# FFN unit pipeline: a fourth combined pair per unit, a new item order, and weight sums formed by accumulating DMAs

A Trainium2 kernel in Tile, reviewed for correctness before it was run.

## The reference

~~~python
import jax, jax.numpy as jnp
from jax import lax
import numpy as np
D_MODEL = 2048
BATCH = 1
SEQ = 256
DEPTH = 2
SSM_EXPAND = 2
D_INNER = SSM_EXPAND * D_MODEL
SSM_HEAD_DIM = 64
SSM_HEADS = D_INNER // SSM_HEAD_DIM
SSM_GROUPS = 8
SSM_STATE = 128
CONV_WIDTH = 4
CHUNK = 256
GN = SSM_GROUPS * SSM_STATE
CONV_DIM = D_INNER + 2 * GN
IN_PROJ_DIM = D_INNER + CONV_DIM + SSM_HEADS
N_Q_HEADS = 32
N_KV_HEADS = 4
HEAD_DIM = 64
WINDOW = 128
BLOCK = 128
KV_DIM = N_KV_HEADS * HEAD_DIM
D_FF = -(-8 * D_MODEL // (3 * 256)) * 256
N_A_LAYERS = DEPTH // 2
N_B_LAYERS = DEPTH - N_A_LAYERS
EPS = 1e-6
kernel_name = "yoco_ssd_swa_sink_alibi_sandwich"
def rmsnorm(x, w):
    xf = x.astype(jnp.float32)
    xf = xf * lax.rsqrt(jnp.mean(xf * xf, axis=-1, keepdims=True) + EPS)
    return (xf * w.astype(jnp.float32)).astype(x.dtype)
def causal_depthwise_conv(u, w, b):
    out = lax.conv_general_dilated(
        u, w[:, None, :].astype(u.dtype), window_strides=(1,),
        padding=[(CONV_WIDTH - 1, 0)],
        dimension_numbers=("NWC", "WIO", "NWC"),
        feature_group_count=u.shape[-1])
    return out + b.astype(u.dtype)
def ssd_chunked_scan(x, dt, A, Bm, Cm):
    b, L = x.shape[0], x.shape[1]
    R = SSM_HEADS // SSM_GROUPS
    pad = (-L) % CHUNK
    n_chunks = (L + pad) // CHUNK
    def to_chunks(t):
        t = jnp.pad(t.astype(jnp.float32), [(0, 0), (0, pad)] + [(0, 0)] * (t.ndim - 2))
        t = t.reshape((b, n_chunks, CHUNK) + t.shape[2:])
        return jnp.moveaxis(t, 1, 0)
    xc = to_chunks(x.reshape(b, L, SSM_GROUPS, R, SSM_HEAD_DIM))
    dtc = to_chunks(dt.reshape(b, L, SSM_GROUPS, R))
    Bc = to_chunks(Bm)
    Cc = to_chunks(Cm)
    A_gr = A.astype(jnp.float32).reshape(SSM_GROUPS, R)
    causal = jnp.tril(jnp.ones((CHUNK, CHUNK), dtype=bool))
    def step(state, inp):
        xq, dtq, Bq, Cq = inp
        cum = jnp.moveaxis(jnp.cumsum(dtq * A_gr, axis=1), 1, -1)
        seg = cum[..., :, None] - cum[..., None, :]
        decay = jnp.where(causal, jnp.exp(jnp.where(causal, seg, 0.0)), 0.0)
        xdt = xq * dtq[..., None]
        cb = jnp.einsum("bign,bjgn->bgij", Cq, Bq)
        y_diag = jnp.einsum("bgij,bgrij,bjgrp->bigrp", cb, decay, xdt)
        y_off = jnp.einsum("bign,bgrpn,bgri->bigrp", Cq, state, jnp.exp(cum))
        decay_to_end = jnp.exp(cum[..., -1:] - cum)
        new_state = (state * jnp.exp(cum[..., -1])[..., None, None]
                     + jnp.einsum("bjgn,bgrj,bjgrp->bgrpn", Bq, decay_to_end, xdt))
        return new_state, y_diag + y_off
    state0 = jnp.zeros((b, SSM_GROUPS, R, SSM_HEAD_DIM, SSM_STATE), jnp.float32)
    _, y = lax.scan(step, state0, (xc, dtc, Bc, Cc))
    y = jnp.moveaxis(y, 0, 1).reshape(b, n_chunks * CHUNK, SSM_HEADS, SSM_HEAD_DIM)
    return y[:, :L]
def mamba2_mixer(u, w_in, conv_w, conv_b, dt_bias, A_log, D_skip, norm_w, w_out):
    b, L, _ = u.shape
    proj = u @ w_in
    z, xBC, dt_raw = jnp.split(proj, [D_INNER, D_INNER + CONV_DIM], axis=-1)
    xBC = jax.nn.silu(causal_depthwise_conv(xBC, conv_w, conv_b))
    xs, Bm, Cm = jnp.split(xBC, [D_INNER, D_INNER + GN], axis=-1)
    dt = jax.nn.softplus(dt_raw.astype(jnp.float32) + dt_bias.astype(jnp.float32))
    A = -jnp.exp(A_log.astype(jnp.float32))
    xh = xs.reshape(b, L, SSM_HEADS, SSM_HEAD_DIM)
    y = ssd_chunked_scan(xh, dt, A,
                         Bm.reshape(b, L, SSM_GROUPS, SSM_STATE),
                         Cm.reshape(b, L, SSM_GROUPS, SSM_STATE))
    y = y + D_skip.astype(jnp.float32)[:, None] * xh.astype(jnp.float32)
    y = y.reshape(b, L, D_INNER) * jax.nn.silu(z.astype(jnp.float32))
    yg = y.reshape(b, L, SSM_GROUPS, D_INNER // SSM_GROUPS)
    yg = yg * lax.rsqrt(jnp.mean(yg * yg, axis=-1, keepdims=True) + EPS)
    y = (yg.reshape(b, L, D_INNER) * norm_w.astype(jnp.float32)).astype(u.dtype)
    return y @ w_out
def shared_kv(h, kv_norm_w, w_kv):
    b, L, _ = h.shape
    kv = rmsnorm(h, kv_norm_w) @ w_kv
    k, v = jnp.split(kv, 2, axis=-1)
    return (k.reshape(b, L, N_KV_HEADS, HEAD_DIM), v.reshape(b, L, N_KV_HEADS, HEAD_DIM))
def alibi_slopes():
    h = jnp.arange(1, N_Q_HEADS + 1, dtype=jnp.float32)
    return jnp.exp2(-8.0 * h / N_Q_HEADS)
def sliding_window_sink_attention(u, w_q, k, v, sinks, w_o):
    b, L, _ = u.shape
    R = N_Q_HEADS // N_KV_HEADS
    pad = (-L) % BLOCK
    nb = (L + pad) // BLOCK
    def to_blocks(t):
        t = jnp.pad(t, [(0, 0), (0, pad)] + [(0, 0)] * (t.ndim - 2))
        return t.reshape((b, nb, BLOCK) + t.shape[2:])
    def with_prev(t):
        prev = jnp.concatenate([jnp.zeros_like(t[:, :1]), t[:, :-1]], axis=1)
        return jnp.concatenate([prev, t], axis=2)
    q = (u @ w_q).reshape(b, L, N_KV_HEADS, R, HEAD_DIM)
    qb = to_blocks(q).astype(jnp.float32)
    kw = with_prev(to_blocks(k)).astype(jnp.float32)
    vw = with_prev(to_blocks(v)).astype(jnp.float32)
    scores = jnp.einsum("bnqkrd,bnskd->bnkrqs", qb, kw) * (HEAD_DIM ** -0.5)
    qi = jnp.arange(BLOCK)[:, None]
    sj = jnp.arange(2 * BLOCK)[None, :]
    dist = (BLOCK + qi - sj).astype(jnp.float32)
    key_pos = (jnp.arange(nb)[:, None, None] - 1) * BLOCK + sj[None]
    valid = (dist >= 0) & (dist < WINDOW) & (key_pos >= 0)
    slopes = alibi_slopes().reshape(N_KV_HEADS, R, 1, 1)
    logits = scores - slopes * dist
    logits = jnp.where(valid[None, :, None, None], logits, -jnp.inf)
    sink = sinks.astype(jnp.float32).reshape(1, 1, N_KV_HEADS, R, 1, 1)
    m = jnp.maximum(jnp.max(logits, axis=-1, keepdims=True), sink)
    p = jnp.exp(logits - m)
    denom = jnp.sum(p, axis=-1, keepdims=True) + jnp.exp(sink - m)
    probs = p / denom
    out = jnp.einsum("bnkrqs,bnskd->bnqkrd", probs, vw)
    out = out.reshape(b, nb * BLOCK, N_Q_HEADS * HEAD_DIM)[:, :L].astype(u.dtype)
    return out @ w_o
def swiglu(u, w_gate, w_up, w_down):
    return (jax.nn.silu(u @ w_gate) * (u @ w_up)) @ w_down
def setup_inputs(seed: int = 0) -> dict:
    key = jax.random.key(seed)
    ks = jax.random.split(key, 20)
    f32 = jnp.float32
    nA, nB = N_A_LAYERS, N_B_LAYERS
    def normal(k, shape, scale):
        return jax.random.normal(k, shape, f32) * scale
    x = jax.random.normal(ks[0], (BATCH, SEQ, D_MODEL), f32)
    norm_w = 1.0 + normal(ks[1], (DEPTH, 4, D_MODEL), 0.02)
    ssm_w_in = normal(ks[2], (nA, D_MODEL, IN_PROJ_DIM), D_MODEL ** -0.5)
    ssm_conv_w = normal(ks[3], (nA, CONV_WIDTH, CONV_DIM), CONV_WIDTH ** -0.5)
    ssm_conv_b = normal(ks[4], (nA, CONV_DIM), 0.01)
    dt0 = jnp.exp(jax.random.uniform(ks[5], (nA, SSM_HEADS), f32, np.log(1e-3), np.log(1e-1)))
    ssm_dt_bias = dt0 + jnp.log(-jnp.expm1(-dt0))
    ssm_A_log = jnp.log(jax.random.uniform(ks[6], (nA, SSM_HEADS), f32, 1.0, 16.0))
    ssm_D = 1.0 + normal(ks[7], (nA, SSM_HEADS), 0.02)
    ssm_norm_w = 1.0 + normal(ks[8], (nA, D_INNER), 0.02)
    ssm_w_out = normal(ks[9], (nA, D_INNER, D_MODEL), D_INNER ** -0.5)
    kv_norm_w = 1.0 + normal(ks[10], (D_MODEL,), 0.02)
    w_kv = normal(ks[11], (D_MODEL, 2 * KV_DIM), D_MODEL ** -0.5)
    attn_w_q = normal(ks[12], (nB, D_MODEL, N_Q_HEADS * HEAD_DIM), D_MODEL ** -0.5)
    attn_sinks = normal(ks[13], (nB, N_Q_HEADS), 0.5)
    attn_w_o = normal(ks[14], (nB, N_Q_HEADS * HEAD_DIM, D_MODEL), (N_Q_HEADS * HEAD_DIM) ** -0.5)
    ffn_w_gate = normal(ks[15], (DEPTH, D_MODEL, D_FF), D_MODEL ** -0.5)
    ffn_w_up = normal(ks[16], (DEPTH, D_MODEL, D_FF), D_MODEL ** -0.5)
    ffn_w_down = normal(ks[17], (DEPTH, D_FF, D_MODEL), D_FF ** -0.5)
    return {"x": x, "norm_w": norm_w,
            "ssm_w_in": ssm_w_in, "ssm_conv_w": ssm_conv_w, "ssm_conv_b": ssm_conv_b,
            "ssm_dt_bias": ssm_dt_bias, "ssm_A_log": ssm_A_log, "ssm_D": ssm_D,
            "ssm_norm_w": ssm_norm_w, "ssm_w_out": ssm_w_out,
            "kv_norm_w": kv_norm_w, "w_kv": w_kv,
            "attn_w_q": attn_w_q, "attn_sinks": attn_sinks, "attn_w_o": attn_w_o,
            "ffn_w_gate": ffn_w_gate, "ffn_w_up": ffn_w_up, "ffn_w_down": ffn_w_down}
def reference(x, norm_w, ssm_w_in, ssm_conv_w, ssm_conv_b, ssm_dt_bias, ssm_A_log, ssm_D,
              ssm_norm_w, ssm_w_out, kv_norm_w, w_kv, attn_w_q, attn_sinks, attn_w_o,
              ffn_w_gate, ffn_w_up, ffn_w_down):
    h = x
    k_shared, v_shared = None, None
    for layer in range(DEPTH):
        g = norm_w[layer]
        if layer < N_A_LAYERS:
            i = layer
            mix = mamba2_mixer(rmsnorm(h, g[0]), ssm_w_in[i], ssm_conv_w[i], ssm_conv_b[i],
                               ssm_dt_bias[i], ssm_A_log[i], ssm_D[i], ssm_norm_w[i], ssm_w_out[i])
        else:
            if layer == N_A_LAYERS:
                k_shared, v_shared = shared_kv(h, kv_norm_w, w_kv)
            j = layer - N_A_LAYERS
            mix = sliding_window_sink_attention(rmsnorm(h, g[0]), attn_w_q[j], k_shared, v_shared,
                                                attn_sinks[j], attn_w_o[j])
        h = h + rmsnorm(mix, g[1])
        ffn = swiglu(rmsnorm(h, g[2]), ffn_w_gate[layer], ffn_w_up[layer], ffn_w_down[layer])
        h = h + rmsnorm(ffn, g[3])
    return h
_drawn_inputs = setup_inputs
def setup_inputs(seed=0):
    import zlib
    import numpy as np
    out = dict(_drawn_inputs(seed))
    spreads = {}
    factors = {'ssm_conv_b': 3.985,
     'ssm_D': 4.529,
     'ssm_norm_w': 2.796,
     'kv_norm_w': 4.181,
     'attn_sinks': 6.683}
    for name, (base, spread) in spreads.items():
        noise = np.random.default_rng([zlib.crc32(name.encode()), seed]).standard_normal(out[name].shape)
        drawn = base * np.exp(spread * noise) if base else spread * noise
        out[name] = __import__('jax').numpy.asarray(drawn.astype(out[name].dtype))
    for name, factor in factors.items():
        out[name] = (out[name] * factor).astype(out[name].dtype)
    return out
~~~

## The kernel before

This version passed the check below.

Parts that the change does not touch are left out, as marked.

~~~python
from contextlib import ExitStack
import concourse.bass as bass
import concourse.tile as tile
from concourse import mybir
from concourse.masks import make_identity
from concourse._compat import with_exitstack
F32 = mybir.dt.float32
F32R = mybir.dt.float32r
AF = mybir.ActivationFunctionType
ALU = mybir.AluOpType
AX = mybir.AxisListType
P = 128
T = 256
NT = 2
D = 2048
KD = D // P
DI = 4096
NG = 8
FF = 5632
KF = FF // P
EPS = 1e-6
NH = 64
CW = 512
HW = CW // 2
SUB = 2
RAWB = 5
CVB = 4
SPAIRS = 3
def both(*pairs):
    return [(c, i) for i in pairs for c in "AB"]
def pair_order(kts, npairs, lead, each, last_a):
    rest = range(npairs, kts // SUB)
    a_ = [("A", i) for i in rest]
    b_ = [("B", i) for i in rest]
    n = lead + each * npairs
    na = len(a_) - last_a
    subs = a_[:na] + b_[: n - na]
    seq = subs[:lead]
    for i in range(npairs):
        seq += [("M", i)] + subs[lead + each * i : lead + each * (i + 1)]
    return seq + [("E", 0)] + a_[na:] + b_[n - na :]
UNIT = both(3) + [("M", 0)] + both(4) + [("M", 1)] + both(5) + [("M", 2), ("E", 0)] + both(6, 7)
DOWN = [pair_order(KF, 6, 8, 3, 4), pair_order(KF, 8, 2, 2, 4)]
WOUT = [pair_order(DI // P, 3, 13, 3, 2), pair_order(DI // P, 6, 2, 2, 3)]
class Weights:
    def __init__(self, nc, pool, specs, scaled, raw_ahead=RAWB - 1, cv_ahead=CVB - 1):
        self.nc, self.pool, self.specs, self.scaled = nc, pool, specs, scaled
        self.raw_ahead, self.cv_ahead = raw_ahead, cv_ahead
        self.subs, self.first = [], {}
        for i, (key, ap) in enumerate(specs):
            if isinstance(ap, tuple):
                if ap[0] == "b":
                    for part in ("a", "g", "13", "24"):
                        self.subs.append((i, part, SUB, CW, key + part))
                continue
            a = ap.shape[1]
            n = ap.shape[2]
            per = (SUB * CW) // n
            for s in range(0, a, per):
                self.first.setdefault(key, len(self.subs))
                self.subs.append((i, s, per, n, key))
        self.raw = []
        self.cv = []
        self.pin = lambda ins: ins
        self.pos = 0
    def _load(self, upto):
        while len(self.raw) < min(upto, len(self.specs)):
            key, ap = self.specs[len(self.raw)]
            if isinstance(ap, tuple):
                t = self.pool.tile([P, 2, CW], F32, tag="raw", name="raw", bufs=RAWB)
                for k in range(2):
                    self.nc.sync.dma_start(t[:, k : k + 1, :], ap[1 + k])
            else:
                _, a, n = ap.shape
                t = self.pool.tile([P, a, n], F32, tag="raw", name="raw", bufs=RAWB)
                self.nc.sync.dma_start(t[:], ap)
            self.raw.append(t)
    def _mixed(self, i, part):
        ta, tb = self.raw[i - 1], self.raw[i]
        return {"a": lambda: ta[:], "g": lambda: tb[:, 0:1, :], "13": lambda: self.t13[:],
                "24": lambda: self.t24[:]}[part]()
    def _sums(self, i):
        ta, tb = self.raw[i - 1], self.raw[i]
        t13, t24 = [self.spool.tile([P, 2, CW], F32, tag="t%d" % n, name="t%d" % n) for n in (13, 24)]
        self.t13, self.t24 = t13, t24
        for o, p, q in ((t13[:], ta[:], tb[:, 1:2, :].broadcast_to([P, 2, CW])),
                        (t24[:, 0, :], t13[:, 0, :], ta[:, 1, :]),
                        (t24[:, 1, :], t24[:, 0, :], tb[:, 0, :])):
            self.keep(self.nc.vector.tensor_tensor(o, p, q, ALU.add))
    def _convert(self, upto):
        nc = self.nc
        while len(self.cv) < min(upto, len(self.subs)):
            i, s, per, n, key = self.subs[len(self.cv)]
            self._load(i + 1)
            if isinstance(s, str):
                src = self._mixed(i, s)
                per = src.shape[1]
            else:
                src = self.raw[i][:, s : s + per, :]
            hi = self.pool.tile([P, per, n], F32R, tag="whi", name="whi", bufs=CVB)
            lo = self.pool.tile([P, per, n], F32R, tag="wlo", name="wlo", bufs=CVB)
            if key in self.scaled:
                k0 = per * (len(self.cv) - self.first[key])
                for k in range(per):
                    f = self.scaled[key][:, k0 + k : k0 + k + 1]
                    nc.scalar.activation(hi[:, k, :], src[:, k, :], AF.Copy, scale=f)
                    nc.vector.scalar_tensor_tensor(lo[:, k, :], src[:, k, :], f, hi[:, k, :].bitcast(F32),
                                                   ALU.mult, ALU.subtract)
            else:
                self.pin(nc.scalar.copy(hi[:], src))
                self.pin(nc.vector.tensor_tensor(lo[:], src, hi[:].bitcast(F32), ALU.subtract))
            if s == "g":
                self._sums(i)
            self.cv.append((hi, lo))
    def start(self):
        self._load(1 + self.raw_ahead)
# ... lines 117 to 128 left out
def tile_yoco(ctx: ExitStack, tc: tile.TileContext, a: dict):
# ... lines 130 to 134 left out
    def wap(w, k0, nk, n0, nn):
        return w.rearrange("(kt p) n -> p kt n", p=P)[:, k0 : k0 + nk, n0 : n0 + nn]
    specs = []
    scaled = {}
    def add(key, w, kts, n0, nn=CW):
        nk = SUB * CW // nn
        for k in range(0, kts, nk):
            specs.append((key, wap(w, k, nk, n0, nn)))
    def add2(key, w, kts, n0):
        for i in range(2):
            add("%s_%d" % (key, i), w, kts, n0 + HW * i, HW)
    for half in range(2):
        if half == 0:
            for k in range(0, KD, 4):
                for i in range(2):
                    specs.append(("B0", wap(w_in, k, 4, 8192 + HW * i, HW)))
            specs.append(("dt", wap(w_in, 0, KD, 10240, 64)))
        else:
            add2("B1", w_in, KD, 8192 + CW)
        add2("C%d" % half, w_in, KD, 9216 + CW * half)
# ... lines 155 to 157 left out
    def add_pairs(key, order, *blocks):
        (wa, ca), (wb, cb) = blocks
        for kind, i in order:
            e, o = SUB * i, SUB * i + 1
            if kind == "M":
                specs.append((key + "M", ("a", wap(wa, e, 1, ca, CW), wap(wb, o, 1, cb, CW))))
                specs.append((key + "M", ("b", wap(wa, o, 1, ca, CW), wap(wb, e, 1, cb, CW))))
            elif kind != "E":
                w, c = blocks["AB".index(kind)]
                specs.append((key + kind, wap(w, e, SUB, c, CW)))
    for p in range(2):
        wo = a["ssm_w_out"][0]
        add_pairs("wout_%d" % p, WOUT[p], (wo, 2 * CW * p), (wo, 2 * CW * p + CW))
    def add_ffn(l):
        wg, wu = a["ffn_w_gate"][l], a["ffn_w_up"][l]
        for u in range(FF // CW):
            if u == 0:
                add("gate%d_%d" % (l, u), wg, KD, CW * u)
                add("up%d_%d" % (l, u), wu, KD, CW * u)
                continue
            add_pairs("unit%d_%d" % (l, u), UNIT, (wg, CW * u), (wu, CW * u))
        wd = a["ffn_w_down"][l]
        for p in range(2):
            add_pairs("down%d_%d" % (l, p), DOWN[p], (wd, 2 * CW * p), (wd, 2 * CW * p + CW))
    add_ffn(0)
    add("kv", a["w_kv"], KD, 0)
    for c in range(4):
        add2("q%d" % c, a["attn_w_q"][0], KD, CW * c)
    for c in range(4):
        add("wo%d" % c, a["attn_w_o"][0], KD, CW * c)
    add_ffn(1)
    cpool = ctx.enter_context(tc.tile_pool(name="cpool", bufs=1))
    wpool = ctx.enter_context(tc.tile_pool(name="wpool", bufs=1))
    xtpool = ctx.enter_context(tc.tile_pool(name="xtpool", bufs=1))
    psum = ctx.enter_context(tc.tile_pool(name="psum", bufs=8, space=bass.MemoryType.PSUM))
    dram = ctx.enter_context(tc.tile_pool(name="dram", bufs=1, space=bass.MemoryType.DRAM))
    W = Weights(nc, wpool, specs, scaled)
    W.keep = tc.keep_in_program_order
    def bank():
        return psum.tile([P, CW], F32, tag="bank", name="bank")
    ident = cpool.tile([P, P], F32, tag="ident", name="ident")
    make_identity(nc, ident[:])
    neghalf = cpool.tile([P, 1], F32, tag="neghalf", name="neghalf")
    nc.gpsimd.memset(neghalf[:], -0.5)
    def rstd_of(pool, parts, n):
        ms = pool.tile([P, 1], F32, tag="ms", name="ms", bufs=4)
        if parts.shape[1] > 1:
            nc.vector.tensor_reduce(ms[:], parts, AX.X, ALU.add)
            nc.vector.tensor_scalar(ms[:], ms[:], 1.0 / n, EPS, ALU.mult, ALU.add)
        else:
            nc.vector.tensor_scalar(ms[:], parts, 1.0 / n, EPS, ALU.mult, ALU.add)
        rs = pool.tile([P, 1], F32, tag="rs", name="rs", bufs=4)
        nc.gpsimd.tensor_tensor(rs[:], ms[:], neghalf[:], ALU.pow)
        return rs
    def new_xt(pool=xtpool):
        xx = pool.tile([P, KD, 2, T], F32R, tag="xx", name="xx")
        return xx[:, :, 0, :], xx[:, :, 1, :], xx
# ... lines 215 to 217 left out
    def rstd_last(pool, pre, ss):
        ms = pool.tile([P, 1], F32, tag="ms", name="ms", bufs=4)
        nc.vector.tensor_scalar(ms[:], ss, 1.0 / D, pre, ALU.mult, ALU.add)
        rs = pool.tile([P, 1], F32, tag="rs", name="rs", bufs=4)
        nc.gpsimd.tensor_tensor(rs[:], ms[:], neghalf[:], ALU.pow)
        return rs
    def norm_stats(pool, h, t):
        ss = pool.tile([P, 4], F32, tag="ss", name="ss", bufs=4)
        for c in range(4):
            hs = h[:, t, CW * c : CW * (c + 1)]
            junk = pool.tile([P, CW], mybir.dt.bfloat16, tag="junk", name="junk", bufs=1)
# ... lines 229 to 246 left out
    def load_g(pool, vec, tag):
        g = pool.tile([P, D], F32, tag=tag, name=tag)
        nc.sync.dma_start(g[:], vec.rearrange("(o n) -> o n", o=1).broadcast_to([P, D]))
        return g
    gt = cpool.tile([P, 2, 4, KD], F32, tag="gt", name="gt")
    gkv = cpool.tile([P, KD], F32, tag="gkv", name="gkv")
# ... lines 253 to 255 left out
    ones_pp = cpool.tile([P, P], F32, tag="ones_pp", name="ones_pp")
    nc.gpsimd.memset(ones_pp[:], 1.0)
    def bb_mm(o, wh, wl, xx, kt, kts):
        def both():
            nc.tensor.matmul(o, wh, xx[:, kt, :, :].rearrange("p a t -> p (a t)"), start=(kt == 0),
                             stop=(kt == kts - 1))
        if kt == 0:
            both()
        nc.tensor.matmul(o[:, :T], wl, xx[:, kt, 0, :], start=False, stop=False)
        if kt:
            both()
    def b_form(key, xt, kts, hook=None, pre=None):
        xx = xt[2]
# ... lines 269 to 272 left out
        while k0 < kts:
            if pre is not None and k0:
                pre(k0)
            hi, lo, _, per = W.next(key)
# ... lines 277 to 301 left out
    def a_mm(bk, xh, xl, hi, lo, kk, kt, kts, n0, nn, ts=range(NT)):
        for t in ts:
# ... lines 304 to 310 left out
            nc.tensor.matmul(o, sl, wh, start=False, stop=(kt == kts - 1))
    def mixed_x(x, i, o, tmp):
        y = tmp[:, 0, :].rearrange("p (k t) -> p k t", k=2)
        f = tmp[:, 1, :].rearrange("p (n t) -> p n t", n=4)
# ... lines 315 to 320 left out
    class Pairs:
        OUT = ("p2", "p4", "p3", "u1")
# ... lines 323 to 331 left out
        def mm(self, name, s, wh, wl):
# ... lines 333 to 338 left out
            nc.tensor.matmul(o, s[1], wh, start=False, stop=(n == self.total[name]))
        def raw(self, kt, t):
            ts = slice(P * t, P * (t + 1))
            return self.x[0][:, kt, ts], self.x[1][:, kt, ts]
        def rest(self, kind, i, hi, lo, ts=range(NT)):
            names = ("p2", "p4") if kind == "A" else ("p3", "u1")
            for n in range(SUB):
                for t in ts:
                    self.mm(names[t], self.raw(SUB * i + n, t), hi[:, n, :], lo[:, n, :])
        def item(self, item, terms):
            kind, i = item
            bk, key = self.bk, self.key
            if kind == "M":
                e, o = SUB * i, SUB * i + 1
                fm = [(f[:, 0, :], f[:, 1, :]) for f in (self.forms(i)[:, n] for n in range(4))]
                for part, prods in (("a", (("p1", self.raw(e, 0)), ("p3", fm[0]))),
                                    ("g", (("p2", self.raw(o, 0)),)),
                                    ("13", (("p5", fm[1]), ("p7", fm[3]))),
                                    ("24", (("p6", fm[2]), ("p4", self.raw(o, 1))))):
                    hi, lo, _, _ = W.next(key + "M" + part)
                    for n, (name, sx) in enumerate(prods):
                        self.mm(name, sx, hi[:, n, :], lo[:, n, :])
            elif kind == "E":
                g0, g1, u0, u1 = terms
# ... lines 363 to 366 left out
                nc.vector.tensor_tensor(u1, u0, bk["p7"][:], ALU.subtract)
            else:
                hi, lo, _, _ = W.next(key + kind)
                self.rest(kind, i, hi, lo)
    class Stage:
# ... lines 372 to 376 left out
        def pairs(self, p):
            self.pp = Pairs("%s_%d" % (self.key, p), self.orders[p], self.x, lambda i: self.fx[:, i])
        def step(self, item, todo, terms):
            self.pp.item(item, terms)
            if todo and item[0] in "AB":
                f = todo.pop(0)
                if f is not None:
                    f()
        def head(self, n, todo):
            for item in self.orders[0][:n]:
                self.step(item, todo, None)
            self.n = n
        def out(self, c, t):
            return self.pp.bk[Pairs.OUT[2 * c + t]][:]
        def run(self, mix, dp, close, todo, lag):
            fx = self.fx = xtpool.tile([P, 8, 4, 2, P], F32R, tag="xx", name="fx")
            res = dp.tile([P, 2, NT, CW], F32, tag="res", name="res")
            nfx = 0
            def make(i):
                mixed_x(self.x, i, fx[:, i], dp.tile([P, 2, CW], F32, tag="yf", name="yf"))
            def whole(c, t):
                nc.vector.tensor_tensor(self.out(c, t), self.out(c, t), terms[2 * c + t], ALU.add)
            def keep(c):
                for t in range(NT):
                    mix.squares(self.out(c, t), c, t)
                    mix.post(res[:, c, t, :], self.out(c, t), c)
            for p in range(2):
                order = self.orders[p]
                npairs = sum(kind == "M" for kind, _ in order)
                for i in range(nfx, npairs):
                    todo += [lambda i=i: make(i), None]
                nfx = npairs
                if p:
# ... lines 410 to 412 left out
                for n, item in enumerate(order):
                    if p == 0 and n < self.n:
                        continue
                    if p == 1 and n >= len(order) - lag:
                        held.append((item, W.next(self.pp.key + item[0])))
                        continue
                    if item[0] == "E":
                        if p == 0:
                            terms = [res[:, c, t, :] for c in range(2) for t in range(NT)]
                        else:
                            yf = dp.tile([P, 2, CW], F32, tag="yf", name="terms")
# ... lines 424 to 452 left out
    ipool = tc.tile_pool(name="init", bufs=1, side="right")
# ... lines 454 to 456 left out
    def load_x(c):
        xc = ip.tile([P, NT, CW], F32, tag="x0", name="x0", bufs=4)
# ... lines 459 to 482 left out
    def first_unit(key):
# ... lines 484 to 487 left out
        for c in range(4):
            for i in range(2):
                hi, lo, _, per = W.next(key)
                for part in range(2):
                    for kk in range(per):
                        kt = 4 * c + kk
                        for ct in range(2):
                            cs = slice(P * ct, P * (ct + 1))
                            o = bk[2 * i + ct]
                            if (part == 0) == (c < 3):
                                nc.tensor.matmul(o[:], hi[:, kk, cs], xr[2][:, kt, :, :].rearrange("p a t -> p (a t)"),
                                                 start=(kt == 0), stop=(kt == KD - 1))
                            else:
                                nc.tensor.matmul(o[:, :T], lo[:, kk, cs], xr[2][:, kt, 0, :], start=False, stop=False)
                if i == 0 and c < 3:
                    first_xt(c + 1)
                if c == 3:
                    for n in range(2):
                        first_squares(2 * i + n)
        W.cv_ahead, W.pin = CVB - 1, lambda ins: ins
        return bk
    ss0 = [ip.tile([P, 4], F32, tag="ss0", name="ss0", bufs=2) for _ in range(NT)]
    def first_squares(c):
        for t in range(NT):
            junk = ip.tile([P, CW], mybir.dt.bfloat16, tag="junk", name="junk", bufs=1)
            tc.keep_in_program_order(nc.scalar.activation(junk[:], x0[c][:, t, :], AF.Square,
                                                          accum_out=ss0[t][:, c : c + 1]))
    rr0 = ip.tile([P, T], F32, tag="rr0", name="rr0")
    rs0 = []
    def first_rstd():
        for t in range(NT):
            rs0.append(rstd_of(ip, ss0[t][:], D))
    def first_row():
        pr = bank()
        for t in range(NT):
            dg = ip.tile([P, P], F32, tag="dg0", name="dg0", bufs=2)
# ... lines 524 to 526 left out
    def renorm(c):
        ks = slice(4 * c, 4 * c + 4)
        y = ip.tile([P, 4, T], F32, tag="x0", name="y0", bufs=4)
        pin(nc.vector.tensor_tensor(y[:], xr[0][:, ks, :].bitcast(F32), xr[1][:, ks, :].bitcast(F32), ALU.add))
        nc.vector.tensor_tensor(y[:], y[:], rr0[:].unsqueeze(1).broadcast_to([P, 4, T]), ALU.mult)
        split_bank(xt[0][:, ks, :], xt[1][:, ks, :], y[:])
    warm(18)
    first = (xr, rr0, first_unit, first_squares, first_rstd, first_row, renorm)
    def open_y():
        nc.sync.dma_start(gkv[:], a["kv_norm_wt"])
        ipool.__exit__(None, None, None)
        yp = tc.tile_pool(name="ypool", bufs=1, side="right")
        pool = yp.__enter__()
        yh = pool.tile([P, DI // P, T], F32R, tag="yh", name="yh")
        yl = pool.tile([P, DI // P, T], F32R, tag="yl", name="yl")
        return yp, yh, yl
    ssd = tc.tile_pool(name="ssd", bufs=1)
    ypool, yh, yl, queue = ssd_layer(tc, a, ssd.__enter__(), dram, bank, W, xt, open_y, ident, neghalf, b_form,
                                     ones_pp, first, fold, bb_mm)
    wout = Stage("wout", WOUT, (yh, yl))
    wout.head(len(queue) + 1, queue)
    ssd.__exit__(None, None, None)
    hpool = ctx.enter_context(tc.tile_pool(name="hpool", bufs=1))
    hd = dram.tile([P, NT, D], F32, tag="hd", name="hd")
    h = []
    def open_h():
        pool = tc.tile_pool(name="hres", bufs=1)
        h[:] = [pool, pool.__enter__().tile([P, NT, D], F32, tag="h", name="h")]
        return h[1]
    def spill_h():
        for t in range(NT):
            nc.gpsimd.dma_start(hd[:, t, :], h[1][:, t, :])
        h[0].__exit__(None, None, None)
    def fetch_h(src=None):
        ht = open_h()
        for t in range(NT):
            nc.gpsimd.dma_start(ht[:, t, :], hd[:, t, :] if src is None else src[P * t : P * (t + 1), :])
    class Mix:
        def __init__(self, layer, which):
            self.gpost = load_g(hpool, norm_w[layer, which], "gpost")
            self.ss = [hpool.tile([P, 4], F32, tag="mss%d" % t, name="mss", bufs=2) for t in range(NT)]
            self.banks = [None] * 4
            self.rs = [None, None]
        def squares(self, src, c, t):
            junk = hpool.tile([P, CW], mybir.dt.bfloat16, tag="junk", name="junk", bufs=1)
# ... lines 572 to 579 left out
        def sums(self):
            self.pre = []
            for t in range(NT):
                p0 = hpool.tile([P, 1], F32, tag="pre%d" % t, name="pre", bufs=2)
                nc.vector.tensor_reduce(p0[:], self.ss[t][:, 0:3], AX.X, ALU.add)
                nc.vector.tensor_scalar(p0[:], p0[:], 1.0 / D, EPS, ALU.mult, ALU.add)
                self.pre.append(p0)
        def last(self, bk, products):
            for t in range(NT):
# ... lines 589 to 593 left out
            self.banks[3] = bk
    def mix_stage(key, xt, kts, layer, which, hook=None, lag=2):
        xh, xl = xt[:2]
        mix = Mix(layer, which)
        for c in range(3):
            mix.done(a_form("%s%d" % (key, c), xt, kts, hook=hook if c == 0 else None), c)
        mix.sums()
        bk = [bank() for _ in range(NT)]
        nsub = kts // SUB
        held = []
        for s in range(nsub):
            hi, lo, _, per = W.next("%s%d" % (key, 3))
            if s < nsub - lag:
                for kk in range(per):
                    a_mm(bk, xh, xl, hi, lo, kk, SUB * s + kk, kts, 0, CW)
            else:
                held.append((hi, lo, s, per))
        def products(t):
            for hi, lo, s, per in held:
# ... lines 613 to 619 left out
    def a_first(key, mix, g, xt):
# ... lines 621 to 632 left out
        def prod(c, t, subs):
            if len(bk) == t:
                bk.append(bank())
            for n, (hi, lo, _, per) in enumerate(subs):
                for kk in range(per):
                    a_mm(bk, xh, xl, hi, lo, kk, 4 * c + SUB * n + kk, KD, 0, CW, ts=(t,))
# ... lines 639 to 652 left out
    def to_row(pool, rs):
        pr = bank()
        for t in range(NT):
            dg = pool.tile([P, P], F32, tag="dg", name="dg", bufs=1)
            nc.vector.tensor_scalar(dg[:], ident[:], rs[t][:, 0:1], None, ALU.mult)
            nc.tensor.matmul(pr[:, P * t : P * (t + 1)], ones_pp[:], dg[:], start=True, stop=True)
        rr = pool.tile([P, T], F32, tag="rr", name="rr")
        nc.vector.tensor_copy(rr[:], pr[:, :T])
        return rr
    def by_row(o, src, rr):
        nc.vector.tensor_tensor(o.rearrange("p (c t) -> p c t", c=2), src.rearrange("p (c t) -> p c t", c=2),
                                rr[:].unsqueeze(1).broadcast_to([P, 2, T]), ALU.mult)
    def ffn(layer, mix):
        xt = new_xt()
        xh, xl, _ = xt
        with tc.tile_pool(name="ffn%d" % layer, bufs=1, side="right") as fp:
            hid = [fp.tile([P, KF, T], F32R, tag=n, name=n) for n in ("hh", "hl")]
            spool = tc.tile_pool(name="mixed%d" % layer, bufs=1, side="right")
            scr = hpool.tile([P, 2 * NT, CW], F32, tag="gpost", name="scr")
            todo = []
            def hook():
                if todo:
                    f = todo.pop(0)
                    if f is not None:
                        f()
            def store_half(u, t):
                pt = bank()
                for k in range(4):
                    nc.tensor.transpose(pt[:, P * k : P * (k + 1)], scr[:, NT + t, P * k : P * (k + 1)], ident[:])
                ts = slice(P * t, P * (t + 1))
                ks = slice(4 * u, 4 * u + 4)
                split_bank(hid[0][:, ks, ts], hid[1][:, ks, ts], pt[:].rearrange("p (k t) -> p k t", k=4))
            def store(u):
                for t in range(NT):
                    store_half(u, t)
            def unit(u):
                pp = Pairs("unit%d_%d" % (layer, u), UNIT, xt, lambda i: sx[:, i])
                terms = [scr[:, 0, :], scr[:, 1, :], vh[:, 0, :], vh[:, 1, :]]
                stores = []
                for n, item in enumerate(UNIT):
                    pp.item(item, terms)
                    if item[0] == "E":
                        stores = [0, 1]
                    elif stores and item[0] == "B":
                        store_half(u - 1, stores.pop(0))
                for name, part in zip(Pairs.OUT, terms):
                    nc.vector.tensor_tensor(part, pp.bk[name][:], part, ALU.add)
                for t in range(NT):
                    nc.scalar.activation(scr[:, t, :], scr[:, t, :], AF.Silu, scale=rs[t][:, 0:1])
                for t in range(NT):
                    nc.vector.scalar_tensor_tensor(scr[:, NT + t, :], vh[:, t, :], rs[t][:, 0:1], scr[:, t, :],
                                                   ALU.mult, ALU.mult)
            rs = None
            for u in range(FF // CW):
                if u:
                    unit(u)
                    continue
                gb = a_first("gate%d_%d" % (layer, u), mix, gt[:, layer, 2, :], xt)
                rs = row_factor()
                spill_h()
                sp = spool.__enter__()
                W.spool = sp
                sx = sp.tile([P, SPAIRS, 4, 2, P], F32R, tag="sx", name="sx")
                vh = sp.tile([P, 2, CW], F32, tag="vh", name="vh")
                for i in range(SPAIRS):
                    todo += [None, lambda i=i: mixed_x(xt, i, sx[:, i], sp.tile([P, 2, CW], F32, tag="t13", name="yf"))]
                for t in range(NT):
                    nc.scalar.activation(scr[:, t, :], gb[t][:], AF.Silu, scale=rs[t][:, 0:1])
                ub = a_form("up%d_%d" % (layer, u), xt, KD, hook=hook)
                for t in range(NT):
                    nc.vector.scalar_tensor_tensor(scr[:, NT + t, :], ub[t][:], rs[t][:, 0:1], scr[:, t, :],
                                                   ALU.mult, ALU.mult)
            spool.__exit__(None, None, None)
            spool = tc.tile_pool(name="down%d" % layer, bufs=1, side="right")
            W.spool = dp = spool.__enter__()
            todo += [None, lambda: store(FF // CW - 1)]
            def close():
                spool.__exit__(None, None, None)
                fetch_h()
            mix = Stage("down%d" % layer, DOWN, hid).run(Mix(layer, 3), dp, close, todo, 2 if layer == 0 else CVB)
            return mix
    spool = tc.tile_pool(name="wout", bufs=1, side="right")
    W.spool = dp = spool.__enter__()
    def close():
        spool.__exit__(None, None, None)
        fetch_h(x)
    mix = wout.run(Mix(0, 1), dp, close, [], 2)
    ypool.__exit__(None, None, None)
    mix = ffn(0, mix)
    with tc.tile_pool(name="attn", bufs=1, side="right") as ap:
# ... lines 743 to 749 left out
    for t in range(NT):
        for c in (3, 0, 1, 2):
            cs = slice(CW * c, CW * (c + 1))
            if c == 3 and t == NT - 1:
                tmp = hpool.tile([P, 2 * NT, CW], F32, tag="gpost", name="tmp")[:, 0, :]
                nc.scalar.activation(tmp, mix.banks[c][t][:], AF.Copy, scale=mix.rs[t][:, 0:1])
                nc.gpsimd.tensor_tensor(h[1][:, t, cs], h[1][:, t, cs], tmp, ALU.add)
                nc.scalar.dma_start(out[P * t : P * (t + 1), cs], h[1][:, t, cs])
            else:
                add_residual(mix, t, c)
                nc.sync.dma_start(out[P * t : P * (t + 1), cs], h[1][:, t, cs])
    h[0].__exit__(None, None, None)
def ssd_layer(tc, a, sp, dram, bank, W, xt, open_y, ident, neghalf, b_form, ones_pp, first,
# ... lines 763 to 765 left out
    convw = sp.tile([P, 48, 4], F32, tag="convw", name="convw")
    nc.sync.dma_start(convw[:], a["conv_wt"])
    convb = sp.tile([P, 48], F32, tag="convb", name="convb")
    nc.sync.dma_start(convb[:], a["conv_bt"])
    nw = sp.tile([P, 32], F32, tag="nw", name="nw")
    nc.sync.dma_start(nw[:], a["ssm_norm_wt"])
    dch = sp.tile([P, 32], F32, tag="dch", name="dch")
    nc.sync.dma_start(dch[:], a["ssm_D_ct"])
    dtb = sp.tile([NH, 1], F32, tag="dtb", name="dtb")
    nc.sync.dma_start(dtb[:], a["ssm_dt_bias"].rearrange("o h -> h o"))
    alog = sp.tile([NH, 1], F32, tag="alog", name="alog")
    nc.sync.dma_start(alog[:], a["ssm_A_log"].rearrange("o h -> h o"))
    scr = [sp.tile([NH, 3, T], F32, tag="m", name="scr", bufs=4) for _ in range(3)]
    ecst, ones = scr[0][:, 0, :], scr[0][:, 1, :]
    nc.gpsimd.memset(ecst, 2.718281828459045)
    nc.gpsimd.memset(ones, 1.0)
    cmask = sp.tile([P, 384], F32, tag="cmask", name="cmask")
    nc.gpsimd.memset(cmask[:], 1.0)
    for c0 in (0, 256):
        nc.gpsimd.affine_select(cmask[:, c0 : c0 + P], cmask[:, c0 : c0 + P], [[1, P]],
                                ALU.is_ge, 0.0, base=0, channel_multiplier=-1)
    spots = {"d0": scr[0][:, 2, :], "d1": scr[1][:, 0, :], "d2": scr[1][:, 1, :],
             "d3": scr[1][:, 2, :], "d4": scr[2][:, 0, :]}
    sm = spots.get
    aneg = sp.tile([NH, 1], F32, tag="aneg", name="aneg")
    raw, e, dt, cum = sm("d0"), sm("d2"), sm("d4"), sm("d0")
    cumd = dram.tile([NH, T], F32, tag="cumd", name="cumd")
    cumT = sp.tile([P, NT, NH], F32, tag="cumT", name="cumT")
    dtT = sp.tile([P, NT, NH], F32, tag="dtT", name="dtT")
    def dt_prod():
        dps = bank()
        hi, lo, _, per = W.next("dt")
        for kt in range(KD):
            bb_mm(dps[:NH, :], hi[:, kt, :], lo[:, kt, :], xr[2], kt, KD)
        nc.gpsimd.tensor_tensor(aneg[:], ecst[:, 0:1], alog[:], ALU.pow)
        nc.vector.tensor_scalar(aneg[:], aneg[:], -1.0, None, ALU.mult)
        nc.scalar.copy(raw, dps[:NH, T:])
        nc.vector.tensor_tensor(raw, raw, dps[:NH, :T], ALU.add)
    def dt_exp():
        nc.vector.tensor_tensor(raw, raw, rr0[:NH, :], ALU.mult)
        nc.vector.tensor_scalar(raw, raw, dtb[:, 0:1], None, ALU.add)
        na = sm("d1")
        nc.vector.tensor_scalar(na, raw, -1.0, None, ALU.mult)
        nc.vector.tensor_tensor(na, na, raw, ALU.min)
        tc.keep_in_program_order(nc.gpsimd.tensor_tensor(e, ecst, na, ALU.pow))
    def softplus_cumsum():
        den = sm("d1")
# ... lines 813 to 823 left out
        nc.vector.scalar_tensor_tensor(pl, pl, 1.0, s, ALU.add, ALU.mult)
        nc.vector.tensor_scalar(raw, raw, 0.0, None, ALU.max)
        nc.vector.scalar_tensor_tensor(dt, pl, 2.0, raw, ALU.mult, ALU.add)
        da = sm("d1")
        nc.vector.tensor_scalar(da, dt, aneg[:, 0:1], None, ALU.mult)
        nc.vector.tensor_tensor_scan(cum, ones, da, 0.0, ALU.mult, ALU.add)
        nc.gpsimd.dma_start(cumd[:], cum)
    def dt_tok():
        tp = bank()
# ... lines 833 to 838 left out
    def taps(xc, i, ct0, rr=None):
        if rr is not None:
            xs = xc[:, 2 * i : 2 * i + 2, :]
            nc.vector.tensor_tensor(xs, xs, rr[:].unsqueeze(1).broadcast_to([P, 2, T]), ALU.mult)
        for c in range(2):
            src = xc[:, 2 * i + c, :]
            acc = sp.tile([P, T], F32, tag="acc", name="acc", bufs=3)
# ... lines 846 to 852 left out
    def new_xc():
        return sp.tile([P, 4, T], F32, tag="xc", name="xc", bufs=3)
    def conv(xin, key, ct0, rr=None, later=None):
        xc = new_xc()
        for i in range(2):
            bk = b_form("%s_%d" % (key, i), xin, KD, hook=hook)
            fold(xc[:, 2 * i : 2 * i + 2, :], bk)
            if later is not None:
                later.append(lambda i=i: taps(xc, i, ct0, rr))
            else:
                taps(xc, i, ct0, rr)
        return xc
    def make_cb(bb, cc, cbs):
        for gi in range(4):
# ... lines 867 to 869 left out
            cb = sp.tile([P, 384], F32, tag="cb%d" % gi, name="cb")
            nc.vector.tensor_tensor(cb[:], pc[:, :384], cmask[:], ALU.mult)
            cbs.append(cb)
    def decay_rows(g, h2):
        crow = sp.tile([P, 2, T], F32, tag="crow", name="crow", bufs=2)
        h0 = 8 * g + 2 * h2
        nc.sync.dma_start(crow[:], cumd[h0 : h0 + 2, :].rearrange("(o h) t -> o h t", o=1)
                          .broadcast_to([P, 2, T]))
        return crow
    def decay(g, h2, crow, cb):
        m = sp.tile([P, 2, 384], F32, tag="m", name="m", bufs=4)
# ... lines 881 to 886 left out
        nc.scalar.activation(m[:], m[:], AF.Exp)
        nc.vector.tensor_tensor(m[:], m[:], cb[:].unsqueeze(1).broadcast_to([P, 2, 384]), ALU.mult)
        return m
    def x_tok(g, xc):
        xdt = []
        for t in range(NT):
# ... lines 893 to 895 left out
            q = sp.tile([P, 8, 64], F32, tag="xdt", name="xdt", bufs=4)
            nc.vector.tensor_tensor(q[:], pt[:].rearrange("p (h c) -> p h c", h=8),
                                    dtT[:, t, 8 * g : 8 * g + 8].unsqueeze(2).broadcast_to([P, 8, 64]), ALU.mult)
            xdt.append(q)
        return xdt
    def y_prod(ms, xdt):
# ... lines 902 to 913 left out
    def y_gate(g, yb, y, zs):
# ... lines 915 to 918 left out
        nc.scalar.activation(zs[:], y[:], AF.Square)
        nc.gpsimd.tensor_tensor(zs[:, 0:2, :], zs[:, 0:2, :], zs[:, 2:4, :], ALU.add)
        nc.gpsimd.tensor_tensor(zs[:, 0, :], zs[:, 0, :], zs[:, 1, :], ALU.add)
    def y_rstd(zs):
        pr = bank()
        for t in range(NT):
            nc.tensor.matmul(pr[:, t : t + 1], zs[:, 0, P * t : P * (t + 1)], ones_pp[:, 0:1], start=True, stop=True)
        ms = sp.tile([P, NT], F32, tag="yms", name="yms", bufs=2)
        nc.vector.tensor_scalar(ms[:], pr[:, 0:NT], 1.0 / 512, EPS, ALU.mult, ALU.add)
        rs = sp.tile([P, NT], F32, tag="yrs", name="yrs", bufs=2)
        nc.gpsimd.tensor_tensor(rs[:], ms[:], neghalf[:, 0:1].broadcast_to([P, NT]), ALU.pow)
        dg = sp.tile([P, NT, P], F32, tag="ydg", name="ydg", bufs=1)
        for t in range(NT):
# ... lines 932 to 950 left out
    for g in range(NG):
# ... lines 952 to 993 left out
        zs = sp.tile([P, 4, T], F32, tag="z", name="z", bufs=2)
# ... lines 995 to 1018 left out
def attention(tc, a, ap, bank, W, xt, ident, b_form, split_bank, kvb, rs, rr, by_row, fold):
    nc = tc.nc
    HQ = 32
    BIG = 1.0e30
    dm = ap.tile([P, 384], F32, tag="dm", name="dm")
# ... lines 1024 to 1028 left out
    sk = ap.tile([P, HQ], F32, tag="sk", name="sk")
    nc.sync.dma_start(sk[:], a["attn_sinks"].broadcast_to([P, HQ]))
    nsk = ap.tile([P, HQ], F32, tag="nsk", name="nsk")
    nc.vector.tensor_scalar(nsk[:], sk[:], -1.0, None, ALU.mult)
    kd = ap.tile([P, 4, T], F32, tag="kd", name="kd")
    v = ap.tile([P, NT, T], F32, tag="v", name="v")
    kk = ap.tile([P, NT, 4, 2, 64], F32, tag="kk", name="kk")
# ... lines 1036 to 1047 left out
    oh = ap.tile([P, KD, T], F32R, tag="oh", name="oh")
    ol = ap.tile([P, KD, T], F32R, tag="ol", name="ol")
    def scores(j, i, qt, st):
# ... lines 1051 to 1057 left out
        lg = ap.tile([P, 2, 384], F32, tag="lg", name="lg", bufs=4)
        mx = ap.tile([P, 2, 3], F32, tag="mx", name="mx", bufs=3)
# ... lines 1060 to 1066 left out
        nm = ap.tile([P, 2, 2], F32, tag="nm", name="nm", bufs=3)
        nc.vector.scalar_tensor_tensor(nm[:], mx[:, :, 0:2], -0.125, nskb, ALU.mult, ALU.min)
        es = ap.tile([P, 2, 2], F32, tag="es", name="es", bufs=3)
        nc.vector.tensor_tensor(es[:], nm[:], skb, ALU.add)
        dn = ap.tile([P, 2, 2], F32, tag="dn", name="dn", bufs=3)
# ... lines 1072 to 1082 left out
    def pv_rows(i, st):
        lg = st[i]
        pt = ap.tile([P, 2, 384], F32, tag="pt", name="pt", bufs=3)
# ... lines 1086 to 1119 left out
    for j in range(4):
        qt = ap.tile([P, 4, T], F32, tag="qt", name="qt", bufs=2)
# ... lines 1122 to 1140 left out
_INS = ["x", "norm_w", "ssm_w_in", "ssm_dt_bias", "ssm_A_log", "ssm_w_out",
        "w_kv", "attn_w_q", "attn_sinks", "attn_w_o", "ffn_w_gate", "ffn_w_up", "ffn_w_down"]
def kernel(**inputs):
# ... lines 1144 to 1160 left out
    for name, arr in data.items():
        arrays[f"in_{name}_dram"] = arr
        args[name] = nc.dram_tensor(f"in_{name}_dram", arr.shape, _mybir.dt.from_np(arr.dtype),
                                    kind="ExternalInput").ap()
    args["out"] = nc.dram_tensor("out_0_dram", (1, T, D), F32, kind="ExternalOutput").ap()
# ... lines 1166 to 1170 left out
~~~

## The change

The change moves one more pair of K-tiles per FFN unit to the seven-product scheme, so each gate/up unit needs fewer matmuls. To relieve VectorE, the first weight sum `t13` is built by the DMA queues: two plain loads and one accumulating load on the GpSimd queue, issued when the raw weights are prefetched. The fourth set of mixed activations takes no new SBUF: it sits in the last four K-tiles of `hid[0]`, which are not stored until the units are done. `UNIT` is reordered so the four combined items are spread among the plain ones.

~~~diff
--- before.py
+++ after.py
@@ -24,9 +24,9 @@
 HW = CW // 2
 SUB = 2
 RAWB = 5
 CVB = 4
-SPAIRS = 3
+SPAIRS = 4
 def both(*pairs):
     return [(c, i) for i in pairs for c in "AB"]
 def pair_order(kts, npairs, lead, each, last_a):
     rest = range(npairs, kts // SUB)
@@ -38,9 +38,9 @@
     seq = subs[:lead]
     for i in range(npairs):
         seq += [("M", i)] + subs[lead + each * i : lead + each * (i + 1)]
     return seq + [("E", 0)] + a_[na:] + b_[n - na :]
-UNIT = both(3) + [("M", 0)] + both(4) + [("M", 1)] + both(5) + [("M", 2), ("E", 0)] + both(6, 7)
+UNIT = both(4) + [("M", 0)] + both(5) + [("M", 1), ("A", 6), ("M", 2), ("B", 6), ("M", 3), ("E", 0)] + both(7)
 DOWN = [pair_order(KF, 6, 8, 3, 4), pair_order(KF, 8, 2, 2, 4)]
 WOUT = [pair_order(DI // P, 3, 13, 3, 2), pair_order(DI // P, 6, 2, 2, 3)]
 class Weights:
     def __init__(self, nc, pool, specs, scaled, raw_ahead=RAWB - 1, cv_ahead=CVB - 1):
@@ -59,8 +59,10 @@
             for s in range(0, a, per):
                 self.first.setdefault(key, len(self.subs))
                 self.subs.append((i, s, per, n, key))
         self.raw = []
+        self.by_dma = set()
+        self.t13s = []
         self.cv = []
         self.pin = lambda ins: ins
         self.pos = 0
     def _load(self, upto):
@@ -69,8 +71,10 @@
             if isinstance(ap, tuple):
                 t = self.pool.tile([P, 2, CW], F32, tag="raw", name="raw", bufs=RAWB)
                 for k in range(2):
                     self.nc.sync.dma_start(t[:, k : k + 1, :], ap[1 + k])
+                if ap[0] == "b" and key in self.by_dma:
+                    self._first_sums(len(self.raw))
             else:
                 _, a, n = ap.shape
                 t = self.pool.tile([P, a, n], F32, tag="raw", name="raw", bufs=RAWB)
                 self.nc.sync.dma_start(t[:], ap)
@@ -78,15 +82,25 @@
     def _mixed(self, i, part):
         ta, tb = self.raw[i - 1], self.raw[i]
         return {"a": lambda: ta[:], "g": lambda: tb[:, 0:1, :], "13": lambda: self.t13[:],
                 "24": lambda: self.t24[:]}[part]()
+    def _first_sums(self, i):
+        (_, ge, uo), (_, _, ue) = self.specs[i - 1][1], self.specs[i][1]
+        t13 = self.spool.tile([P, 2, CW], F32, tag="t13", name="t13")
+        for k, ap in enumerate((ge, uo)):
+            self.nc.gpsimd.dma_start(t13[:, k : k + 1, :], ap)
+        self.nc.gpsimd.dma_start(t13[:], ue.broadcast_to([P, 2, CW]), accum_op=ALU.add)
+        self.t13s.append(t13)
     def _sums(self, i):
         ta, tb = self.raw[i - 1], self.raw[i]
-        t13, t24 = [self.spool.tile([P, 2, CW], F32, tag="t%d" % n, name="t%d" % n) for n in (13, 24)]
+        if self.specs[i][0] in self.by_dma:
+            t13 = self.t13s.pop(0)
+        else:
+            t13 = self.spool.tile([P, 2, CW], F32, tag="t13", name="t13")
+            self.keep(self.nc.vector.tensor_tensor(t13[:], ta[:], tb[:, 1:2, :].broadcast_to([P, 2, CW]), ALU.add))
+        t24 = self.spool.tile([P, 2, CW], F32, tag="t24", name="t24")
         self.t13, self.t24 = t13, t24
-        for o, p, q in ((t13[:], ta[:], tb[:, 1:2, :].broadcast_to([P, 2, CW])),
-                        (t24[:, 0, :], t13[:, 0, :], ta[:, 1, :]),
-                        (t24[:, 1, :], t24[:, 0, :], tb[:, 0, :])):
+        for o, p, q in ((t24[:, 0, :], t13[:, 0, :], ta[:, 1, :]), (t24[:, 1, :], t24[:, 0, :], tb[:, 0, :])):
             self.keep(self.nc.vector.tensor_tensor(o, p, q, ALU.add))
     def _convert(self, upto):
         nc = self.nc
         while len(self.cv) < min(upto, len(self.subs)):
@@ -192,8 +206,9 @@
     psum = ctx.enter_context(tc.tile_pool(name="psum", bufs=8, space=bass.MemoryType.PSUM))
     dram = ctx.enter_context(tc.tile_pool(name="dram", bufs=1, space=bass.MemoryType.DRAM))
     W = Weights(nc, wpool, specs, scaled)
     W.keep = tc.keep_in_program_order
+    W.by_dma = {"unit%d_%dM" % (l, u) for l in range(2) for u in range(1, FF // CW)}
     def bank():
         return psum.tile([P, CW], F32, tag="bank", name="bank")
     ident = cpool.tile([P, P], F32, tag="ident", name="ident")
     make_identity(nc, ident[:])
@@ -685,9 +700,9 @@
             def store(u):
                 for t in range(NT):
                     store_half(u, t)
             def unit(u):
-                pp = Pairs("unit%d_%d" % (layer, u), UNIT, xt, lambda i: sx[:, i])
+                pp = Pairs("unit%d_%d" % (layer, u), UNIT, xt, lambda i: sxs[i])
                 terms = [scr[:, 0, :], scr[:, 1, :], vh[:, 0, :], vh[:, 1, :]]
                 stores = []
                 for n, item in enumerate(UNIT):
                     pp.item(item, terms)
@@ -711,12 +726,14 @@
                 rs = row_factor()
                 spill_h()
                 sp = spool.__enter__()
                 W.spool = sp
-                sx = sp.tile([P, SPAIRS, 4, 2, P], F32R, tag="sx", name="sx")
+                sx = sp.tile([P, SPAIRS - 1, 4, 2, P], F32R, tag="sx", name="sx")
+                sxs = [sx[:, i] for i in range(SPAIRS - 1)]
+                sxs.append(hid[0][:, KF - 4 : KF, :].rearrange("p n (a t) -> p n a t", a=2))
                 vh = sp.tile([P, 2, CW], F32, tag="vh", name="vh")
                 for i in range(SPAIRS):
-                    todo += [None, lambda i=i: mixed_x(xt, i, sx[:, i], sp.tile([P, 2, CW], F32, tag="t13", name="yf"))]
+                    todo += [None, lambda i=i: mixed_x(xt, i, sxs[i], sp.tile([P, 2, CW], F32, tag="t24", name="yf"))]
                 for t in range(NT):
                     nc.scalar.activation(scr[:, t, :], gb[t][:], AF.Silu, scale=rs[t][:, 0:1])
                 ub = a_form("up%d_%d" % (layer, u), xt, KD, hook=hook)
                 for t in range(NT):
~~~

## The check

The check is the build for the chip, then a run in the instruction-level simulator with its race detector on. The run must end, and the outputs must be finite and agree with the reference within bounds. The ways it can end:

A. it passes
B. a data race: two accesses to the same memory (SBUF, PSUM or DRAM) that nothing orders, a PSUM bank conflict among them
C. a semaphore race: a wait that different increments can meet, or an increment or clear that is not ordered with a wait and can change what the wait sees
D. deadlock or hang: instructions wait on each other for ever, whether the build finds the cycle, the simulator stops, or the run times out
E. NaN or inf turns up in an output or on the way
F. wrong values: finite, but they differ from the reference by more than the check allows
G. a read of memory that was never written or still holds another tile's data, or an access out of bounds
H. the build refuses the kernel: no space, an operand or instruction that the hardware rules do not allow, or a check of the builder such as low-precision accumulation
I. the chip stops the program with an error

## The review, before the run

**Coverage of `UNIT`.** KD/SUB = 8 pairs. Pairs 0–3 are "M". Pairs 4, 5 and 7 come through `both`, and A6 and B6 are listed singly. Every pair occurs once, so the product sums are complete.

**What else depends on the item order.** `unit(u)` also stores the previous unit's hidden tile, and it chooses the moments by walking the list: `if item[0] == "E": stores = [0, 1]`, then `elif stores and item[0] == "B": store_half(u - 1, stores.pop(0))`. It therefore needs two "B" items after "E".
- The old list ended `("E", 0)] + both(6, 7)`, which is A6 B6 A7 B7: two B items, two stores.
- The new list ends `("E", 0)] + both(7)`, which is A7 B7: one B item. B6 now comes before "E", while `stores` is still empty.
- So `store_half(u - 1, 0)` runs and `store_half(u - 1, 1)` never does. Nothing drains `stores` after the loop.
- The next lines of `unit` overwrite `scr[:, NT + t, :]`, so the lost half has no other copy.

For u = 1..10 this leaves `hid[0]` and `hid[1]`, K-tiles 0..39, tokens 128..255, with no writer. Only unit 10 is stored whole, through `store(FF // CW - 1)`, which covers K-tiles 40..43.

**The reader.** `DOWN[0] = pair_order(44, 6, 8, 3, 4)` starts with A6. `rest` calls `self.raw(SUB * i + n, t)` for t = 0 and 1, so K-tile 12, tokens 128..255 goes to a matmul. `mixed_x` reads the low K-tiles as well.

Underneath lies old data. `ypool.__exit__` comes just before `ffn(0, mix)`, and both pools use the right side. `yh` and `yl` held 32 KiB each per partition, and `hh` and `hl` take 44 KiB each. The unwritten columns thus lie largely over bytes of released tiles. The simulator should refuse that read; bytes never written at all would be NaN.

**DMA sums.** Spec "a" is (ge, uo) and spec "b" is (go, ue). The old sum was `ta + tb[:, 1]` = [ge+ue, uo+ue]. `_first_sums` loads ge and uo, then accumulates a broadcast ue: the same values. Accumulation is on the GpSimd queue, which the Trainium skill's DMA page requires. The destination names each element once, only the source repeats, and Tile orders the accumulate after the two loads. Safe.

**`t13` slot.** It has one buffer. The DMA for M2 is emitted after M1's last reads of `t13`. The slot is given at first write and waits for M1's release, and M1's raw loads are on `nc.sync`, so no cycle appears. `t13s.pop(0)` matches load order.

**`W.spool` at load time.** M0b of unit 1 is four specs past the last "up" spec, so with `raw_ahead` 4 it is loaded after `W.spool = sp`. The "down" and "wout" keys are not in `by_dma`. Safe.

**Fourth form in `hid[0]`.** `hid[0][:, KF - 4 : KF, :]` rearranges to [P, 4, 2, 128], F32R, matching `sx[:, i]`. `store(10)` overwrites it after unit 10 in code order, with tracked dependencies. Safe.

**`todo` length.** Eight entries against eight "up" subtiles. This fits if `a_form` calls its hook once per subtile, but that code is not shown.

**Space and PSUM.** `sx` stays at three pairs and `yf` moves to tag `t24`, so SBUF does not grow. The one remaining store still comes after "E", when combined banks are free.

**Least trust:** the store loop in `unit` against the new tail of `UNIT`.

Chances: A 2%, B 2%, C 1%, D 3%, E 10%, F 4%, G 73%, H 4%, I 1%.

Forecast: G

## The result

The version read memory that it had not written, or went out of bounds.

~~~text
RuntimeError: Attempt to read data for sbuf tensor hh_6676 (id: 1000) accessed memory that's potentially conflicting with
  - terms_6512 (line 438, id: 969)
~~~

## The repair

A later version passed the same check. Against the failing version:

~~~diff
--- before.py
+++ after.py
@@ -702,19 +702,19 @@
                     store_half(u, t)
             def unit(u):
                 pp = Pairs("unit%d_%d" % (layer, u), UNIT, xt, lambda i: sxs[i])
                 terms = [scr[:, 0, :], scr[:, 1, :], vh[:, 0, :], vh[:, 1, :]]
                 stores = []
                 for n, item in enumerate(UNIT):
                     pp.item(item, terms)
                     if item[0] == "E":
                         stores = [0, 1]
-                    elif stores and item[0] == "B":
+                    elif stores:
                         store_half(u - 1, stores.pop(0))
                 for name, part in zip(Pairs.OUT, terms):
                     nc.vector.tensor_tensor(part, pp.bk[name][:], part, ALU.add)
                 for t in range(NT):
                     nc.scalar.activation(scr[:, t, :], scr[:, t, :], AF.Silu, scale=rs[t][:, 0:1])
                 for t in range(NT):
                     nc.vector.scalar_tensor_tensor(scr[:, NT + t, :], vh[:, t, :], rs[t][:, 0:1], scr[:, t, :],
                                                    ALU.mult, ALU.mult)
             rs = None
@@ -723,19 +723,20 @@
                     unit(u)
                     continue
                 gb = a_first("gate%d_%d" % (layer, u), mix, gt[:, layer, 2, :], xt)
                 rs = row_factor()
                 spill_h()
                 sp = spool.__enter__()
                 W.spool = sp
                 sx = sp.tile([P, SPAIRS - 1, 4, 2, P], F32R, tag="sx", name="sx")
                 sxs = [sx[:, i] for i in range(SPAIRS - 1)]
-                sxs.append(hid[0][:, KF - 4 : KF, :].rearrange("p n (a t) -> p n a t", a=2))
+                sxs.append(hid[0][:, KF - 4 : KF, :].rearrange("p k t -> p (k t)")
+                           .rearrange("p (a n t) -> p n a t", a=2, n=4))
                 vh = sp.tile([P, 2, CW], F32, tag="vh", name="vh")
                 for i in range(SPAIRS):
                     todo += [None, lambda i=i: mixed_x(xt, i, sxs[i], sp.tile([P, 2, CW], F32, tag="t24", name="yf"))]
                 for t in range(NT):
                     nc.scalar.activation(scr[:, t, :], gb[t][:], AF.Silu, scale=rs[t][:, 0:1])
                 ub = a_form("up%d_%d" % (layer, u), xt, KD, hook=hook)
                 for t in range(NT):
                     nc.vector.scalar_tensor_tensor(scr[:, NT + t, :], ub[t][:], rs[t][:, 0:1], scr[:, t, :],
                                                    ALU.mult, ALU.mult)
~~~

## Which parts matter

Each of these was run through the same check:

- only the part of the repair at lines 711 to 711 (from `elif stores and item[0] == "B":`) of the failing version: passed the check
- only the part of the repair at lines 732 to 732 (from `sxs.append(hid[0][:, KF - 4 : KF, :].rearrange("p n (a t) -> p n a t",`) of the failing version: read memory that it had not written, or went out of bounds, as before

## Why

**The fault.** `UNIT` is not only the order of the matmul items. `unit(u)` also uses it to decide when to store the previous unit's hidden tile:

- `if item[0] == "E": stores = [0, 1]`
- `elif stores and item[0] == "B": store_half(u - 1, stores.pop(0))`

This needs two "B" items after "E". The old list ended `("E", 0)] + both(6, 7)`, which is A6 B6 A7 B7, so both halves were stored. The new list ends `("B", 6), ("M", 3), ("E", 0)] + both(7)`, so only A7 and B7 follow "E". B6 comes while `stores` is still empty. B7 pops 0, and the 1 stays in the list when the loop ends.

**What is lost.** `store_half(u - 1, 1)` writes `ts = slice(P * t, P * (t + 1))` with t = 1, that is tokens 128 to 255, of K-tiles `4 * u` to `4 * u + 3` of the unit it is given. `FF // CW` is 11, so units 1 to 10 each drop that half of units 0 to 9. K-tiles 0 to 39 of `hid[0]` and `hid[1]` have no writer for tokens 128 to 255. The end of `unit` then overwrites `scr[:, NT + t, :]`, so no later step can recover the half. Only unit 10 is stored whole, by `store(FF // CW - 1)`.

**How the message comes about.** The down stage reads `hid` through `rest`, for t = 0 and t = 1. `DOWN[0]` opens with item A6, so in code order its first t = 1 read is K-tile 12, tokens 128 to 255. Those bytes of `hh` were never written as `hh`.

The tool names `terms_6512` from line 438. That is the tile named `terms` in `Stage.run`: line 423 before the change, moved down 15 lines. `down0` makes its own `terms` only in pass p = 1, after its first pass has read `hid`. If the refused read belongs to layer 0, which comes first, the old tile is therefore the one from the "wout" scratch pool. `close()` released that pool before `ffn(0, mix)` opened its pool on the same side.

**The repair.** `elif stores:` lets any item after "E" trigger a store: A7 takes half 0 and B7 takes half 1. Every column the down stage reads then has a writer, so this cures the fault. The run with only line 711 changed passed.

The other part re-views the last four K-tiles of `hid[0]` with strides in the order (a, n, t). Both views are [P, 4, 2, 128] over the same 1024 elements per partition, and writer and reader share whichever view is used. That part alone failed as before, and line 711 alone passed without it, so it is not needed to cure the fault.

The fourth pair, the accumulating DMAs for `t13` and the move of `yf` to tag `t24` all remain in the version that passed.

**Not settled.** The message gives neither the K-tile nor the reading instruction. The pool layout that puts `terms` under `hh` is not printed either.

## On a chip

Yes, there would be harm: nothing writes tokens 128 to 255 of K-tiles 0 to 39, so the down projection of both layers would multiply whatever those bytes last held, and the result would be wrong without any ordering fault to notice. This rests on the code alone; nothing shown ran on a chip.

## The review in hindsight

The review named the cause and the right letter. The deciding step was to ask what else walks `UNIT`: "It therefore needs two "B" items after "E"", followed by counting the tail of the old list and of the new one. It then followed the missing half to its reader, A6 of `DOWN[0]`, and so chose a refused read over plain wrong values. It also judged the accumulating DMAs and the form kept in `hid[0]` safe, and both stand unchanged in the run with only line 711 changed, which passed.

One detail was incomplete. It explained the old bytes by `ypool`, with `yh` and `yl`. The tool names `terms`, a tile of the `dp` scratch pool. The "wout" pool also lay on the right side and was also released before `ffn(0, mix)`, as `close()` shows, and the review did not count it. The verdict does not depend on this.

## What to carry to other kernels

When a schedule list is reordered, find every loop that walks it and count what each loop takes from it, not only whether every work item still appears once. Here the items were complete, but a side job keyed to "B after E" ran once where it needed two turns. A work list such as `stores` should be shown to be empty when the loop ends. Where it is not, follow the undone work to the buffer it should have filled and to that buffer's first reader.
